# A change to a kernel

A Trainium2 kernel in raw Bass. Each change is traced through the code before it is run; then its result is given, and at the end why.

## The inputs

From the reference program:

~~~python
D_MODEL = 1024
BATCH = 1
SEQ = 512
DEPTH = 1
MEM_LEN = 256
HG_HEADS = 4
HG_DK = 128
HG_DV = 128
HG_WIDTH = HG_HEADS * HG_DV
HG_CHUNK = 64
SG_GROUPS = 4
SG_DIM = 128
SG_WIDTH = SG_GROUPS * SG_DIM
SG_CHUNK = 128
MIX_WIDTH = HG_WIDTH + SG_WIDTH
IN_WIDTH = 4 * HG_WIDTH + 2 * SG_WIDTH
X_HEADS = 4
X_HEAD_DIM = D_MODEL // X_HEADS
D_FF = 2816
ALPHA = (2.0 * DEPTH) ** 0.25
BETA = (8.0 * DEPTH) ** -0.25
LN_EPS = 1e-5
GRID_W = 64
CTX_LEN = 256
D_BRANCH = D_MODEL // 2
NA_HEAD_DIM = 64
NA_HEADS = D_BRANCH // NA_HEAD_DIM
WIN_ROWS = 8
WIN_COLS = 16
Q_COLS = 16
BAND_COLS = min(Q_COLS + WIN_COLS, GRID_W)
SHORT_CONV_W = 3
CONF_CONV_W = 31
N_BRANCH = 3
EPS = 1e-6
NEG_INF = -1e30
A_Q = 0 * D_BRANCH
A_K = 1 * D_BRANCH
A_V = 2 * D_BRANCH
A_Z = 3 * D_BRANCH
B_B = 4 * D_BRANCH
B_C = 5 * D_BRANCH
B_V = 6 * D_BRANCH
B_Z = 7 * D_BRANCH
C_GLU = 8 * D_BRANCH
C_Z = 10 * D_BRANCH
GATES = 11 * D_BRANCH
D_IN = GATES + N_BRANCH * D_MODEL
_drawn_inputs = setup_inputs
def setup_inputs(seed=0):
    out = dict(first_inputs(seed))
    for name, value in second_inputs(seed + 1).items():
        if name != "x":
            out[name + "_2"] = value
    return out
def setup_inputs(seed=0):
    import zlib
    import numpy as np
    out = dict(_drawn_inputs(seed))
    spreads = {}
    factors = {'ln1_b': 3.6,
     'hg_norm_g': 3.753,
     'sg_ln_g': 5.224,
     'sg_ln_b': 8.0,
     'sg_b_s': 3.923,
     'ln2_b': 4.285,
     'mem_ln_g': 8.0,
     'mem_ln_b': 8.0,
     'ln3_b': 4.113,
     'ln4_b': 4.294,
     'ctx_2': 3.162,
     'q_norm_g_2': 8.0,
     'k_norm_g_2': 8.0,
     'rpb_2': 41.192,
     'conv_conf_b_2': 8.0,
     'ln_conf_g_2': 6.695,
     'ln_conf_b_2': 26.2}
    for name, (base, spread) in spreads.items():
        noise = np.random.default_rng([zlib.crc32(name.encode()), seed]).standard_normal(out[name].shape)
        drawn = base * np.exp(spread * noise) if base else spread * noise
        out[name] = __import__('jax').numpy.asarray(drawn.astype(out[name].dtype))
    for name, factor in factors.items():
        out[name] = (out[name] * factor).astype(out[name].dtype)
    return out
~~~

## The kernel

This version passes the check below. Parts that the changes do not touch are left out, as marked.

~~~python
from contextlib import ExitStack
import concourse.bass as bass
import numpy as np
from concourse import mybir
F32 = mybir.dt.float32
F32R = mybir.dt.float32r
I32 = mybir.dt.int32
ACT = mybir.ActivationFunctionType
ALU = mybir.AluOpType
AX = mybir.AxisListType.X
P = 128
T = 512
D = 1024
KD = D // P
# ... lines 15 to 27 left out
HD = 64
# ... lines 29 to 45 left out
S_WOUT = S_MIX + 24
S_MEMK = S_WOUT + KD
S_MEMV = S_MEMK + KD
# ... lines 49 to 113 left out
def hybrid_blocks(nc, stream, ada_in, cond_in, x_in, mem_in, ctx_in, cols_in, const_in, mask_in, rows_in, wst_in, band_in, rpb_in,
                  out):
    with ExitStack() as ctx:
# ... lines 117 to 145 left out
        zsum, rstd = work[:, 0], work[:, 1]
        sq = sb("sq", [P, 2, T])
# ... lines 148 to 228 left out
        zsum_step, n_mean, n_cent, n_sq, n_acc, n_stat, n_std, n_xn, n_hi, n_raw, n_lo = (
            sem(n) for n in ("zsum_step", "n_mean", "n_cent", "n_sq", "n_acc", "n_stat", "n_std", "n_xn",
# ... lines 231 to 255 left out
        m_raw, m_hi_s, m_lo_s, na_conv_b = (sem(n) for n in ("m_raw", "m_hi_s", "m_lo_s", "na_conv_b"))
        out_done = sem("out_done")
        LN_EXP = "natural_log_exp_and_others"
        def inverse_root(chain, dst, src, eps):
            chain.link(nc.scalar.activation(dst, src, ACT.Ln, bias=eps_c[:, eps:eps + 1]))
            return nc.scalar.activation(dst, dst, ACT.Exp, scale=-0.5)
        def result(eng, st, g):
            eng.wait_ge(strip_done, st.n + 1)
            return proj[:, g.slot]
        def split_hi(act, st):
            if isinstance(st.n, int) and st.n >= STRIPS:
                return
            act.wait_ge(raw_in[st.slot], 16 * st.turn + 16)
            ge(act, strip_done, st.n - (RING - 1))
            nc.scalar.activation(w_hi[:, st.slot], raw[:, st.slot], ACT.Copy).then_inc(hi_ready, 1)
        def split_lo(dve, st):
            if isinstance(st.n, int) and st.n >= STRIPS:
                return
            dve.wait_ge(hi_ready, st.n + 1)
            nc.vector.tensor_tensor(w_lo[:, st.slot], raw[:, st.slot], w_hi[:, st.slot].bitcast(F32),
                                    ALU.subtract).then_inc(lo_ready, 1)
        def product(dst, wh, wl, xh, xl, start, stop, moving_weights=False):
            for n, (a, b) in enumerate(((wh, xh), (wh, xl), (wl, xh))):
                if moving_weights:
                    a, b = b, a
                mm = nc.tensor.matmul(dst, a, b, start=start and n == 0, stop=stop and n == 2)
            return mm
        def feature_strip(pe, st, g, xh, xl, first=0, blocks=SB, last=True, order=None, ready=None, n=T, blk0=0):
            pe.wait_ge(lo_ready, st.n + 1)
            if first == 0:
                ge(pe, proj_read[g.slot], g.turn)
            for j, k in enumerate(order or range(blocks)):
                if ready:
                    ready(k)
                at = (blk0 + k) * P
                mm = product(proj[:, g.slot, :n], w_hi[:, st.slot, at:at + P], w_lo[:, st.slot, at:at + P],
                             xh[:, first + k], xl[:, first + k], first == 0 and j == 0, last and j == blocks - 1)
            mm.then_inc(strip_done, 1)
        def strip_pair(pe, st, g, xh, xl, ready, order=None):
            both = ((st, g), (st.plus(1), g.plus(1)))
            pe.wait_ge(lo_ready, st.n + 2)
            for _, gg in both:
                ge(pe, proj_read[gg.slot], gg.turn)
            for j, k in enumerate(order or range(KD)):
                ready(k)
                for s, gg in both:
                    mm = product(proj[:, gg.slot], w_hi[:, s.slot, k * P:(k + 1) * P],
                                 w_lo[:, s.slot, k * P:(k + 1) * P], xh[:, k], xl[:, k], j == 0, j == KD - 1)
                    if j == KD - 1:
                        mm.then_inc(strip_done, 1)
        def token_strip(pe, st, q, groups, xh, xl, ready=None):
            pe.wait_ge(lo_ready, st.n + 1)
            for kk in range(2):
                k = 2 * q + kk
                if ready:
                    ready(k)
                for t, g in enumerate(groups):
                    if k == 0:
                        ge(pe, proj_read[g.slot], g.turn)
                    mm = product(proj[:, g.slot], w_hi[:, st.slot, kk * W5:(kk + 1) * W5],
                                 w_lo[:, st.slot, kk * W5:(kk + 1) * W5], xh[:, k, t * P:(t + 1) * P],
                                 xl[:, k, t * P:(t + 1) * P], k == 0, k == KD - 1, moving_weights=True)
            mm.then_inc(strip_done, 1)
        class Norm:
            def __init__(self, k, ck, n, chunks, src, dst, gain, shift, hi, lo, eps, mean, groups=None):
# ... lines 321 to 329 stand in the diff
                self.groups = groups
        def wout_at(n):
            return Nth(S_WOUT + n), Nth(G_WOUT + n)
        def groups_of(g0):
            return [Nth(g0 + c) for c in range(KD)]
        LN1 = Norm(0, 0, T, KD, h, h, lambda c: col("ln1_g", c), lambda c: col("ln1_b", c), a_hi, a_lo, 0, mean_d,
                   groups_of(G_DOWN1))
        MEMN = Norm(1, 1, M, KD, side, side, lambda c: col("mem_g", c), lambda c: col("mem_b", c), side_hi, side_lo,
                    1, mean_d)
        LN2 = Norm(2, 2, T, KD, h, h, lambda c: col("ln2_g", c), lambda c: col("ln2_b", c), a_hi, a_lo, 0, mean_d,
                   [wout_at(c)[1] for c in range(KD)])
        CTXN = Norm(3, None, M, KD, side, side, lambda c: mod_a[:, 1, c:c + 1], lambda c: modv[:, c, 1:2],
                    side_hi, side_lo, 2, mean_d)
        LN3 = Norm(4, 3, T, KD, h, h, lambda c: col("ln3_g", c), lambda c: col("ln3_b", c), a_hi, a_lo, 0, mean_d,
                   groups_of(G_XO))
        LN4 = Norm(5, 4, T, KD, h, h, lambda c: col("ln4_g", c), lambda c: col("ln4_b", c), None, None, 0, mean_d,
                   groups_of(G_DOWN2))
        MODN = Norm(6, None, T, KD, h, hm, lambda c: mod_a[:, 0, c:c + 1], lambda c: modv[:, c, 0:1], a_hi, a_lo, 2,
                    mean_d)
        CONFN = Norm(7, 5, T, KW, y[:, 2], y[:, 2], lambda c: col("lnc_g", c), lambda c: col("lnc_b", c), None, None,
                     2, mean_w)
        def pe_mean(pe, m):
            if not m.groups:
                pe.wait_ge(zsum_step, m.z0 + 1 + m.chunks)
                nc.tensor.matmul(aux[:, 0, :m.n], m.mean[:], zsum[:, :m.n], start=True, stop=True).then_inc(n_mean, 1)
                return
            pe.wait_ge(zsum_step, m.z0 + m.chunks)
            nc.tensor.matmul(aux[:, 0], m.mean[:], zsum, start=True, stop=False)
            g = m.groups[-1]
            pe.wait_ge(proj_read[g.slot], g.turn + 1)
            nc.tensor.matmul(aux[:, 0], m.mean[:], h[:, KD - 1], start=False, stop=True).then_inc(n_mean, 1)
        def pe_stats(pe, m):
            if m.summed:
                pe.wait_ge(n_acc, m.a0 + m.chunks - 1)
                nc.tensor.matmul(aux[:, 1, :m.n], m.mean[:], rstd[:, :m.n], start=True, stop=True).then_inc(n_stat, 1)
                return
            for c in range(m.chunks):
# ... lines 367 to 375 stand in the diff
                nc.scalar.preload_act_table_set(LN_EXP)
            for c in range(lo, hi or m.chunks):
                if m.ck is None:
                    ready(c)
                else:
                    act.wait_ge(n_cent, 8 * m.ck + c + 1)
                if c >= 2 and m.summed:
                    act.wait_ge(n_acc, m.a0 + max(1, c - 2))
                elif c >= 2:
                    act.wait_ge(n_stat, m.t0 + c - 1)
                nc.scalar.activation(sq[:, c % 2, :m.n], m.src[:, c], ACT.Square,
                                     bias=shift(c) if shift else 0.0).then_inc(n_sq, 1)
        def act_std(act, m, chain):
            act.wait_ge(n_stat, m.t0 + (1 if m.summed else m.chunks))
            inverse_root(chain, rstd[:, :m.n], aux[:, 1, :m.n], m.eps).then_inc(n_std, 1)
        def dve_normalise(dve, m, lo=0, hi=None, before=None):
            if lo == 0:
                dve.wait_ge(n_std, m.k + 1)
            for c in range(lo, m.chunks + 1 if hi is None else hi):
                if c < m.chunks:
                    if before is not None:
                        dve.wait_ge(n_raw, before.r0 + c + 1)
                    nc.vector.scalar_tensor_tensor(m.dst[:, c], m.src[:, c], m.gain(c), rstd[:, :m.n], ALU.mult,
                                                   ALU.mult).then_inc(n_xn, 1)
                if c >= 1 and m.lo is not None:
                    dve.wait_ge(n_hi, m.h0 + c)
                    nc.vector.scalar_tensor_tensor(m.lo[:, c - 1], m.dst[:, c - 1], m.shift(c - 1),
                                                   m.hi[:, c - 1].bitcast(F32), ALU.add,
                                                   ALU.subtract).then_inc(n_lo, 1)
        def act_hi(act, m, lo=0, hi=None):
            for c in range(lo, m.chunks if hi is None else hi):
                act.wait_ge(n_xn, m.c0 + c + 1)
                nc.scalar.activation(m.hi[:, c], m.dst[:, c], ACT.Identity, bias=m.shift(c)).then_inc(n_hi, 1)
        def pool_shift(pool, m):
            for c in range(m.chunks):
                if m.hi is not None:
                    pool.wait_ge(n_lo, m.h0 + c + 1)
                else:
                    pool.wait_ge(n_sq, MODN.c0 + c + 1)
                nc.gpsimd.tensor_scalar(m.dst[:, c], m.dst[:, c], 1.0, m.shift(c), ALU.mult, ALU.add).then_inc(n_raw, 1)
        def pool_squares(pool, m):
            for c in range(1, m.chunks):
                pool.wait_ge(n_sq, m.c0 + c + 1)
                if c > 1:
# ... lines 420 to 425 stand in the diff
            for c in range(m.chunks):
                ready(c)
                pool.wait_ge(zsum_step, m.z0 + 1 + c)
                nc.gpsimd.tensor_tensor(zsum[:, :m.n], zsum[:, :m.n], m.src[:, c], ALU.add).then_inc(zsum_step, 1)
        def pool_residual_sum(pool, m, beside=None):
            ge(pool, n_mean, m.ck)
            nc.gpsimd.memset(zsum, 0.0).then_inc(zsum_step, 1)
            for c in range(KD - 1):
                g = m.groups[c]
                pool.wait_ge(proj_read[g.slot], g.turn + 1)
                pool.wait_ge(zsum_step, m.z0 + 1 + c)
                nc.gpsimd.tensor_tensor(zsum, zsum, h[:, c], ALU.add).then_inc(zsum_step, 1)
                if c == 1 and beside:
                    beside()
        def lo_ready_of(pe, m):
            return lambda k: pe.wait_ge(n_lo, m.h0 + k + 1)
        def dve_residual(dve, s0, g0, factor, per_out=1, before=None):
            if before is not None:
                dve.wait_ge(n_raw, before.r0 + KD)
            with dve.Fori(0, KD // RING) as i:
                for q in range(RING):
                    for j in range(per_out):
                        st = Nth(s0 + q * per_out + j, RING * per_out, i)
                        split_lo(dve, st.plus(3))
                    g = Nth(g0 + q, RING, i)
                    res = result(dve, st, g)
                    hc = h[:, bass.ds(RING * i + q, 1)].rearrange("p a t -> p (a t)")
                    nc.vector.scalar_tensor_tensor(hc, res, factor, hc, ALU.mult,
                                                   ALU.add).then_inc(proj_read[g.slot], 1)
        def act_splits(act, s0, n):
            assert n % RING == 0
            with act.Fori(0, n // RING) as i:
                for q in range(RING):
                    split_hi(act, Nth(s0 + 3 + q, RING, i))
        def pe_ffn(pe, s0, g0, ready, pair=False):
            def two(i, first):
                if first and pair:
                    strip_pair(pe, Nth(s0), Nth(g0), a_hi, a_lo, ready)
                for j in range(2 if first and pair else 0, 4):
                    feature_strip(pe, Nth(s0 + j, 4, i), Nth(g0 + j, 4, i), a_hi, a_lo,
                                  ready=ready if first and j == 0 else None)
            two(0, True)
            with pe.Fori(1, KF // 2) as i:
                two(i, False)
        def pe_down(pe, s0, g0, hid0):
            with pe.Fori(0, KD // RING) as i:
                for q in range(RING):
                    for j in range(DOWN_STRIPS):
                        if q == 0:
                            pe.wait_ge(hid_l, hid0 + min(KF, SB * (j + 1)))
                        feature_strip(pe, Nth(s0 + q * DOWN_STRIPS + j, RING * DOWN_STRIPS, i), Nth(g0 + q, RING, i),
                                      hid_hi, hid_lo, first=SB * j, blocks=min(SB, KF - SB * j),
                                      last=(j == DOWN_STRIPS - 1))
        def act_ffn(act, s0, g0):
            def two(i, first):
                for j in range(4):
                    st, g = Nth(s0 + j, 4, i), Nth(g0 + j, 4, i)
                    split_hi(act, st.plus(3))
                    if j % 2 == 0:
                        res = result(act, st, g)
                        if not first:
                            act.wait_ge(proj_read[g.plus(1).slot], g.plus(1).turn)
                        nc.scalar.activation(sq[:, j // 2], res, ACT.Silu).then_inc(proj_read[g.slot], 1)
                    else:
                        act.wait_ge(proj_read[g.slot], g.turn + 1)
                        hc = hid_hi[:, bass.ds(2 * i + j // 2, 1)].rearrange("p a t -> p (a t)") if not first \
# ... lines 492 to 496 left out
        def dve_ffn(dve, s0, g0, hid0):
            def two(i, first):
                for j in range(4):
                    st, g = Nth(s0 + j, 4, i), Nth(g0 + j, 4, i)
                    split_lo(dve, st.plus(3))
                    if j % 2:
# ... lines 503 to 505 left out
                        nc.vector.tensor_tensor(work[:, j // 2], sq[:, j // 2], res,
# ... lines 507 to 534 left out
        def dve_down_ada(dve):
            for a in range(ADA_STRIPS):
# ... lines 537 to 539 left out
                if a % DOWN_STRIPS == DOWN_STRIPS - 1:
                    hc = h[:, a // DOWN_STRIPS]
                    nc.vector.scalar_tensor_tensor(hc, result(dve, st, g), 0.5 / ALPHA, hc, ALU.mult,
                                                   ALU.add).then_inc(proj_read[g.slot], 1)
        def dve_ada_bias(dve):
            dve.wait_ge(ada_step, 2 * ADA_STRIPS)
            nc.vector.tensor_tensor(modv[:], modv[:], col("b_ada", 0, 3 * KD).unsqueeze(2).to_broadcast(
                [P, 3 * KD, 2]), ALU.add).then_inc(ada_out, 1)
        def act_only_splits(act, s0, lo, hi):
            for n in range(lo, hi):
                split_hi(act, Nth(s0 + n + 3))
        def dve_only_splits(dve, s0, lo, hi):
            for n in range(lo, hi):
                split_lo(dve, Nth(s0 + n + 3))
# ... lines 554 to 762 left out
        def dve_mix(dve, chain):
# ... lines 764 to 768 left out
            def gating(gg):
# ... lines 770 to 773 left out
                nc.vector.tensor_tensor(dst, dst, rows[:, 2, gg * P:(gg + 1) * P].unsqueeze(1).to_broadcast(
                    [P, TB, P]), ALU.add).then_inc(v_out, 1)
                dve.wait_ge(v_out, 2 * gg + 1)
                nc.vector.tensor_tensor(su[:, gg], su[:, gg], aux[:, gg], ALU.mult).then_inc(v_out, 1)
            for i in range(24):
                st, g = Nth(S_MIX + i), Nth(G_MIX + i)
                split_lo(dve, st.plus(3))
                if i < 4:
                    dve.wait_ge(m_sig, i + 1)
                    nc.vector.tensor_scalar(md[:, i], md[:, i], lbv[:, 5, i:i + 1], lbv[:, 4, i:i + 1], ALU.mult,
                                            ALU.add).then_inc(m_f, 1)
                    dve.wait_ge(proj_read[g.slot], g.turn + 1)
                    nc.vector.tensor_scalar(mk[:, i], mk[:, i], lbv[:, 5, i:i + 1], None, ALU.mult).then_inc(m_k, 1)
                if i == 4:
                    dve.wait_ge(m_lf, 1)
                    dve.wait_ge(m_fresh, 2)
                    for hd in range(HH):
                        nc.vector.tensor_tensor_scan(mb[:, hd], work[:, 0], md[:, hd], 0.0, ALU.mult,
                                                     ALU.add).then_inc(m_b, 1)
# ... lines 793 to 825 left out
                if i == 17:
                    state = mk[:, 0:3].rearrange("p c (h d) -> p c h d", h=HH)
                    for cc in range(TB - 1):
# ... lines 829 to 831 left out
                        else:
                            dve.wait_ge(i_state, 4 * cc - 3)
                            for hd in range(HH):
                                nc.vector.scalar_tensor_tensor(state[:, cc, hd], state[:, cc - 1, hd],
                                                               decay[:, hd, cc:cc + 1],
                                                               aux[:, cc, hd * P:(hd + 1) * P], ALU.mult,
                                                               ALU.add).then_inc(i_state, 1)
# ... lines 839 to 864 left out
        def pool_mix(pool):
# ... lines 866 to 882 left out
            for n in range(2):
# ... lines 884 to 886 left out
                nc.gpsimd.tensor_tensor(sv[:], sv[:], rows[:, n].unsqueeze(1).to_broadcast([P, TB, W5]),
                                        (ALU.mult, ALU.add)[n]).then_inc(v_gain, 1)
# ... lines 889 to 899 left out
        def pe_memkv(pe, lo, hi):
            for n in range(lo, hi):
                if n < KD:
                    feature_strip(pe, Nth(S_MEMK + n), Nth(G_MEMK + n), side_hi, side_lo, n=M,
                                  ready=lo_ready_of(pe, MEMN) if n == 0 else None)
                else:
                    half = (n - KD) // 4
                    token_strip(pe, Nth(S_MEMK + n), n % 4, [Nth(G_MEMV + MB * half + t) for t in range(MB)],
                                side_hi, side_lo)
        def act_memkv(act, lo, hi):
            for n in range(lo, hi):
                st = Nth(S_MEMK + n)
                if n:
                    split_hi(act, st.plus(3))
                if n < KD:
                    g = Nth(G_MEMK + n)
                    nc.scalar.activation(memk[:, n], result(act, st, g)[:, :M],
                                         ACT.Copy).then_inc(proj_read[g.slot], 1)
                elif n % 4 == 3:
                    half = (n - KD) // 4
                    for t in range(MB):
                        g = Nth(G_MEMV + MB * half + t)
                        nc.scalar.activation(memv[:, t, half * W5:(half + 1) * W5], result(act, st, g),
                                             ACT.Copy).then_inc(proj_read[g.slot], 1)
# ... lines 924 to 967 left out
        def dve_attention(dve, chain):
# ... lines 969 to 978 left out
            def take(u):
# ... lines 980 to 982 left out
                lo, hi = dst
                g = Nth(G_PV + u)
                nc.vector.tensor_tensor(lo, proj[:, g.slot].rearrange("p (d t) -> p d t", d=2), hi.bitcast(F32),
# ... lines 986 to 990 left out
            dve_only_splits(dve, S_CTXK, 0, KW)
# ... lines 992 to 1059 left out
        def pe_ctxv(pe, lo, hi):
            for n in range(lo, hi):
# ... lines 1062 to 1076 left out
        def pe_na(pe, i, first):
# ... lines 1078 to 1100 left out
            def values_of_pair(u):
# ... lines 1102 to 1105 left out
                for b in range(4):
                    for n in range(2):
                        lo = HD * n
                        v = vband[:, 2 * cb + b, lo:lo + HD] if b < 2 else cv_c[:, b - 2, lo:lo + HD]
                        mm = nc.tensor.matmul(aux[lo:lo + HD, 3, cb * P:(cb + 1) * P], v,
# ... lines 1111 to 1229 left out
        CONV_TAPS = {2: 5, 3: 5, 4: 4, 5: 2, 6: 3, 7: 4, 8: 4, 9: 4}
# ... lines 1231 to 1235 left out
        def dve_conv(dve, c, step, chain):
# ... lines 1237 to 1242 left out
            t0 = sum(n for s, n in CONV_TAPS.items() if s < step)
            for tap in range(t0, t0 + CONV_TAPS[step]):
                src = glu[:, tap:tap + T]
                if tap == 0:
                    ins = nc.vector.tensor_scalar(dst, src, wtap[:, 0:1], wtap[:, TAPS:TAPS + 1], ALU.mult, ALU.add)
                else:
                    ins = nc.vector.scalar_tensor_tensor(dst, src, wtap[:, tap:tap + 1], dst, ALU.mult, ALU.add)
# ... lines 1250 to 1253 left out
        def dve_na(dve, i, first, chain):
            link = chain.link
            def top(u):
# ... lines 1257 to 1260 left out
                link(nc.vector.tensor_tensor(aux[:, u % 2, :M], aux[:, u % 2, :M], bias[:, u % 2, kind], ALU.add))
# ... lines 1262 to 1267 left out
            for j in range(NA_STRIPS):
# ... lines 1269 to 1300 left out
                if j == 10:
# ... lines 1302 to 1311 left out
                    for k in (1, 2):
                        link(nc.vector.scalar_tensor_tensor(acc, cv[:, k:k + T], wtap[:, TAPS + 1 + k:TAPS + 2 + k],
                                                            acc, ALU.mult, ALU.add))
# ... lines 1315 to 1325 left out
        def pool_na(pool, i, first):
# ... lines 1327 to 1336 left out
            for hd in range(2):
                for kind in range(3):
                    tab = btab[:, hd].rearrange("p (r m) -> p r m", m=RPB_W)[:, :, BIAS_AT + BIAS_OFF[kind]:
                                                                             BIAS_AT + BIAS_OFF[kind] + BAND]
                    nc.gpsimd.tensor_tensor(bias[:, hd, kind].rearrange("p (r m) -> p r m", m=BAND), tab,
                                            band[:, kind].rearrange("p (r m) -> p r m", m=BAND),
                                            ALU.add).then_inc(b_ready, 1)
# ... lines 1344 to 1381 left out
        def dve_merge(dve, i, first, chain, fill=None):
            link = chain.link
            for q in range(RING):
                n = RING * i + q
                for j in range(MERGE_STRIPS):
# ... lines 1387 to 1392 left out
                    for br in ((0, 1), (2,))[j - 3]:
# ... lines 1394 to 1400 left out
                        if br == 1:
                            link(nc.vector.tensor_tensor(mrg[:, 1], gate[:, 0], gate[:, 1], ALU.add))
                        if br == 2:
                            nc.vector.tensor_tensor(mrg[:, 0], mrg[:, 1], gate[:, 2], ALU.add).then_inc(m_raw, 1)
# ... lines 1405 to 1423 left out
                    load(s, t, 1)
        @block.gpsimd
        def _(pool):
            for dst, value in ((ones_full, 1.0), (mean_d, 1.0 / D), (mean_w, 1.0 / W5), (mean_p, 1.0 / P)):
                nc.gpsimd.memset(dst[:], value).then_inc(const_set, 1)
            for n, value in enumerate((LN_EPS / ALPHA ** 2, LN_EPS, EPS, 0.0)):
                nc.gpsimd.memset(eps_c[:, n:n + 1], value).then_inc(const_set, 1)
            pool.wait_ge(hid_l, KF)
            pool_residual_sum(pool, LN1)
            pool.wait_ge(in_cols, 16)
            pool_shift(pool, LN1)
            pool_mix(pool)
            pool.wait_ge(mix_lo, HH)
            pool.wait_ge(mix_lo_pool, HH)
            pool.dma_start(side[:], mem_in).then_inc(in_mem, 16)
            pool_sum(pool, MEMN, lambda c: pool.wait_ge(in_mem, 16) if c == 0 else None)
            pool_residual_sum(pool, LN2, beside=lambda: pool_squares(pool, MEMN))
            pool_shift(pool, LN2)
            pool.wait_ge(n_lo, MEMN.h0 + KD)
            pool.dma_start(side[:], ctx_in).then_inc(in_ctx, 16)
            pool_squares(pool, CTXN)
            pool_residual_sum(pool, LN3)
            pool_shift(pool, LN3)
            pool.wait_ge(hid_l, 2 * KF)
            pool_residual_sum(pool, LN4)
            pool_shift(pool, LN4)
            pool.wait_ge(n_lo, MODN.h0 + KD)
            nc.gpsimd.memset(cv[:], 0.0).then_inc(b_edge, 1)
            nc.gpsimd.memset(glu[:], 0.0).then_inc(b_edge, 1)
            pool.dma_start(band[:].rearrange("p k t -> p (k t)"), band_in).then_inc(in_band, 16)
            pool.wait_ge(in_band, 16)
            pool.wait_ge(ck_ready, 1)
            for t in range(MB):
                g = Nth(G_CTXV + t)
                pool.wait_ge(proj_read[g.slot], g.turn + 1)
            pool_na(pool, 0, True)
            with pool.Fori(1, KW) as i:
                pool_na(pool, i, False)
            pool_sum(pool, CONFN, lambda c: pool.wait_ge(na_conv, c + 1))
        @block.scalar
        def _(act):
            chain = Chain(act, act_step)
            act.dma_start(cols[:], cols_in).then_inc(in_cols, 16)
            act.dma_start(consts[:].rearrange("p a t -> p (a t)"), const_in).then_inc(in_const, 16)
            nc.scalar.preload_act_table_set(LN_EXP)
            act.wait_ge(const_set, 8)
            split_hi(act, Nth(0))
            for c in range(KD):
                act.wait_ge(in_x[c // 2], 16)
                nc.scalar.activation(a_hi[:, c], h[:, c], ACT.Copy).then_inc(x_hi, 1)
            split_hi(act, Nth(1))
            split_hi(act, Nth(2))
            act.wait_ge(lb_max, 2)
            nc.scalar.activation(lbv[:, 1:3], lbv[:, 1:3], ACT.Exp).then_inc(lb_exp, 1)
            act_ffn(act, S_FFN1, G_FFN1)
            act_down_ada(act)
            act_squares(act, LN1)
            act_std(act, LN1, chain)
            act_hi(act, LN1)
            act_mix(act, chain)
            for n in range(KD):
                act_only_splits(act, S_WOUT, n + 1, n + 2)
                if n == 3:
                    act_squares(act, MEMN)
                if n == 5:
# ... lines 1489 to 1498 stand in the diff
            act_memkv(act, 14, 16)
            for n in range(KD):
                st, g = Nth(S_XQ + n), Nth(G_XQ + n)
                split_hi(act, st.plus(3))
                nc.scalar.activation(xq[:, n], result(act, st, g), ACT.Copy,
                                     scale=float(2 * P) ** -0.5).then_inc(proj_read[g.slot], 1)
                if n == 1:
                    act_squares(act, CTXN, ready=lambda c: act.wait_ge(in_ctx, 16), hi=4)
                if n == 2:
                    act_squares(act, CTXN, ready=lambda c: act.wait_ge(in_ctx, 16), lo=4)
                if n == 4:
                    act_std(act, CTXN, chain)
                if 4 <= n < 8:
                    act_hi(act, CTXN, *MEM_HI_PARTS[n - 4])
            act_attention(act)
            act_ctxk_norm(act, chain)
            act_only_splits(act, S_XO, 0, KD)
            act_squares(act, LN3)
            act_only_splits(act, S_CTXV, 0, 2)
            act_std(act, LN3, chain)
            act_only_splits(act, S_CTXV, 2, 4)
            act_ctxv_take(act)
            act_hi(act, LN3)
            act_ffn(act, S_FFN2, G_FFN2)
            act_splits(act, S_DOWN2, DOWN_STRIPS * KD)
            act_squares(act, LN4)
            act_std(act, LN4, chain)
            act_squares(act, MODN, ready=lambda c: act.wait_ge(n_xn, LN4.c0 + c + 1), shift=LN4.shift)
            act_std(act, MODN, chain)
            act_hi(act, MODN)
            act_na(act, 0, True, chain)
            with act.Fori(1, KW) as i:
                chain.enter(2, i - 1)
                act_na(act, i, False, chain)
                chain.leave(KW - 1)
            def split_y(b):
                for k in range(KW):
                    if b == 2:
                        act.wait_ge(y_c, k + 1)
                    else:
                        act.wait_ge((na_ya, na_yb)[b], KW)
                    nc.scalar.activation(y_hi[:, KW * b + k], y[:, b, k], ACT.Copy).then_inc(y_hi_s, 1)
            def conf_silu():
                act_std(act, CONFN, chain)
                for c in range(KW):
                    act.wait_ge(n_xn, CONFN.c0 + c + 1)
                    nc.scalar.activation(y[:, 2, c], y[:, 2, c], ACT.Silu,
                                         bias=CONFN.shift(c)).then_inc(y_silu, 1)
            nc.scalar.activation(zc[:], zc[:], ACT.Silu).then_inc(y_silu, 1)
            act_squares(act, CONFN)
            act.wait_ge(u_pv, UN * KW)
            act.wait_ge(na_conv, KW)
            act_merge(act, 0, True, [lambda: (split_y(0), conf_silu()), lambda: (split_y(1), split_y(2)),
                                     lambda: None])
            with act.Fori(1, KD // RING) as i:
                act_merge(act, i, False)
            for n in range(KD):
                split_hi(act, Nth(S_WO + n + 3))
                g = Nth(G_WO + n)
                act.wait_ge(proj_read[g.slot], g.turn + 1)
                act.dma_start(out[n], h[:, n]).then_inc(out_done, 16)
            act.wait_ge(out_done, 16 * KD)
        @block.vector
        def _(dve):
            chain = Chain(dve, dve_step)
            link = chain.link
            dve.wait_ge(in_cols, 16)
            a, b = col("lb", 0, HH), col("lb", HH, HH)
            link(nc.vector.tensor_tensor(lbv[:, 0], a, b, ALU.max))
            nc.vector.tensor_tensor(lbv[:, 1], a, lbv[:, 0], ALU.subtract).then_inc(lb_max, 1)
            nc.vector.tensor_tensor(lbv[:, 2], b, lbv[:, 0], ALU.subtract).then_inc(lb_max, 1)
            link(nc.vector.tensor_scalar(qg8[:], col("qn_g"), float(HD) ** -0.5, None, ALU.mult))
            split_lo(dve, Nth(0))
            for c in range(KD):
                dve.wait_ge(x_hi, c + 1)
                nc.vector.tensor_tensor(a_lo[:, c], h[:, c], a_hi[:, c].bitcast(F32), ALU.subtract).then_inc(x_lo, 1)
            split_lo(dve, Nth(1))
            split_lo(dve, Nth(2))
            dve.wait_ge(lb_exp, 1)
            link(nc.vector.tensor_tensor(lbv[:, 3], lbv[:, 1], lbv[:, 2], ALU.add))
            link(nc.vector.reciprocal(lbv[:, 6], lbv[:, 3]))
            link(nc.vector.tensor_tensor(lbv[:, 4], lbv[:, 1], lbv[:, 6], ALU.mult))
            link(nc.vector.tensor_scalar(lbv[:, 5], lbv[:, 4], -1.0, 1.0, ALU.mult, ALU.add))
            dve_ffn(dve, S_FFN1, G_FFN1, 0)
            dve_down_ada(dve)
            dve_centre(dve, LN1)
            dve_normalise(dve, LN1)
            dve_ada_bias(dve)
            dve_mix(dve, chain)
            dve.wait_ge(n_raw, LN1.r0 + KD)
            for n in range(KD):
                st, g = wout_at(n)
                nc.vector.scalar_tensor_tensor(h[:, n], result(dve, st, g), 1.0 / ALPHA, h[:, n], ALU.mult,
                                               ALU.add).then_inc(proj_read[g.slot], 1)
                split_lo(dve, st.plus(4))
                if n == 3:
# ... lines 1595 to 1603 stand in the diff
            dve.wait_ge(ada_out, 1)
            for which in range(2):
                nc.vector.scalar_tensor_tensor(mod_a[:, which], modv[:, KD:2 * KD, which], 1.0, col("norm_g", 0, KD),
                                               ALU.add, ALU.mult).then_inc(mod_ready, 1)
            dve_only_splits(dve, S_MEMK, 14, 16)
            for n in range(KD):
                split_lo(dve, Nth(S_XQ + n + 3))
                if n == 4:
                    dve.wait_ge(mod_ready, 2)
                if 4 <= n < 8:
                    dve_normalise(dve, CTXN, *MEM_PARTS[n - 4])
            dve_attention(dve, chain)
            dve_ctxk_norm(dve)
            dve_residual(dve, S_XO, G_XO, 1.0 / ALPHA, before=LN2)
            dve_centre(dve, LN3)
            dve_only_splits(dve, S_CTXV, 0, 2)
            dve_only_splits(dve, S_CTXV, 2, 4)
            dve_normalise(dve, LN3)
            dve_ffn(dve, S_FFN2, G_FFN2, KF)
            dve_residual(dve, S_DOWN2, G_DOWN2, 0.5 / ALPHA, DOWN_STRIPS, before=LN3)
            dve_centre(dve, LN4)
            dve_normalise(dve, LN4)
            dve_normalise(dve, MODN, before=LN4)
            dve_na(dve, 0, True, chain)
            with dve.Fori(1, KW) as i:
                chain.enter(NA_LINKS, i - 1)
                dve_na(dve, i, False, chain)
                chain.leave(KW - 1)
            def split_y(b):
                for k in range(KW):
                    dve.wait_ge(y_hi_s, KW * b + k + 1)
                    nc.vector.tensor_tensor(y_lo[:, KW * b + k], y[:, b, k], y_hi[:, KW * b + k].bitcast(F32),
                                            ALU.subtract).then_inc(y_lo_s, 1)
            def conf_end():
                dve_normalise(dve, CONFN)
                for c in range(KW):
                    dve.wait_ge(y_silu, c + 2)
                    nc.vector.tensor_tensor(y[:, 2, c], y[:, 2, c], zc[:, c], ALU.mult).then_inc(y_c, 1)
            dve_centre(dve, CONFN)
            dve_merge(dve, 0, True, chain, [lambda: (split_y(0), conf_end()), lambda: (split_y(1), split_y(2)),
                                            lambda: None])
            with dve.Fori(1, KD // RING) as i:
                chain.enter(RING, i - 1)
                dve_merge(dve, i, False, chain)
                chain.leave(KD // RING - 1)
            for n in range(KD):
                st, g = Nth(S_WO + n), Nth(G_WO + n)
                split_lo(dve, st.plus(3))
                nc.vector.scalar_tensor_tensor(h[:, n], result(dve, st, g), modv[:, 2 * KD + n, 0:1], h[:, n],
                                               ALU.mult, ALU.add).then_inc(proj_read[g.slot], 1)
        @block.tensor
        def _(pe):
            pe.wait_ge(const_set, 8)
            pe_ffn(pe, S_FFN1, G_FFN1, lambda k: pe.wait_ge(x_lo, k + 1))
            pe_down(pe, S_DOWN1, G_DOWN1, 0)
            pe_mean(pe, LN1)
            pe_stats(pe, LN1)
            pe.wait_ge(in_const, 16)
            pe_mix(pe)
            mix_ready = lambda k: pe.wait_ge(mix_lo, k - HH + 1) if k >= HH else pe.wait_ge(mix_lo_pool, k + 1)
            strip_pair(pe, *wout_at(0), mix_h, mix_l, mix_ready, order=MIX_ORDER)
            for n in range(2, KD):
                if n == 6:
                    pe_stats(pe, MEMN)
                feature_strip(pe, *wout_at(n), mix_h, mix_l)
# ... lines 1669 to 1678 stand in the diff
                if n == 3:
                    pe_stats(pe, CTXN)
            pe_attention(pe)
            pe_ctxk_norm(pe)
            for u in range(UNITS - RING, UNITS):
                g = Nth(G_PV + u)
                pe.wait_ge(proj_read[g.slot], g.turn + 1)
            with pe.Fori(0, KD // RING) as i:
                for q in range(RING):
                    feature_strip(pe, Nth(S_XO + q, RING, i), Nth(G_XO + q, RING, i), a_hi, a_lo)
            pe_mean(pe, LN3)
            pe_ctxv(pe, 0, 2)
            pe_stats(pe, LN3)
            pe_ctxv(pe, 2, 4)
            pe_ffn(pe, S_FFN2, G_FFN2, lo_ready_of(pe, LN3), pair=True)
            pe_down(pe, S_DOWN2, G_DOWN2, KF)
            pe_mean(pe, LN4)
            pe_stats(pe, LN4)
            pe_stats(pe, MODN)
            pe_na(pe, 0, True)
            with pe.Fori(1, KW) as i:
                pe_na(pe, i, False)
            pe_mean(pe, CONFN)
            pe_merge(pe, 0, True, [lambda: pe_stats(pe, CONFN), lambda: None, lambda: None])
            with pe.Fori(1, KD // RING) as i:
                pe_merge(pe, i, False)
            for n in range(KD):
                feature_strip(pe, Nth(S_WO + n), Nth(G_WO + n), m_hi, m_lo,
                              ready=(lambda k: pe.wait_ge(m_lo_s, k + 1)) if n == 0 else None)
def feature_major(w):
    k, n = w.shape
    return w.reshape(k // P, P, n // P, P).transpose(2, 1, 0, 3).reshape(n // P, P, k)
def token_major(w):
    return w.reshape(4, 2, P, W5).transpose(0, 2, 1, 3).reshape(4, P, 2 * W5)
def down_strips(w):
    blocks = feature_major(w)
    return np.pad(blocks, ((0, 0), (0, 0), (0, DOWN_STRIPS * SB * P - F_FF))).reshape(
        KD, P, DOWN_STRIPS, SB * P).transpose(0, 2, 1, 3).reshape(KD * DOWN_STRIPS, P, SB * P)
def vector_cols(v):
    return v.reshape(-1, P).T
def weight_stream(i):
    def ffn(tag):
        gate, up = feature_major(i[tag + "_w_gate"][0]), feature_major(i[tag + "_w_up"][0])
        return [np.stack([gate, up], 1).reshape(2 * KF, P, SB * P), down_strips(i[tag + "_w_down"][0])]
    w_in = i["w_in"][0]
    q, fz, iv, g, u, v = (w_in[:, n * W5:(n + 1) * W5] for n in range(6))
    parts = ffn("ffn1")
    parts += [feature_major(fz), feature_major(q), token_major(iv), token_major(v), feature_major(u),
              feature_major(g)]
    parts += [feature_major(i["w_out"][0])]
    w_v = i["xa_w_v"][0]
    w2 = i["w_in_2"][0]
    part = [w2[:, n * W5:(n + 1) * W5] for n in range(11)]
    parts += [feature_major(i["xa_w_k"][0]), token_major(w_v[:, :W5]), token_major(w_v[:, W5:]),
              feature_major(i["xa_w_q"][0]), feature_major(part[1]), feature_major(i["xa_w_o"][0]),
              token_major(part[2])]
    parts += ffn("ffn2")
    na = [feature_major(part[n]) for n in (8, 9, 1, 0, 2)]
    z = feature_major(part[10])
    zero = np.zeros_like(z[:, :, :4 * P])
    na += [np.concatenate([z[:, :, :4 * P], zero], 2), np.concatenate([z[:, :, 4 * P:], zero], 2)]
    na += [feature_major(part[n]) for n in (3, 4, 5, 6, 7)]
    parts += [np.stack(na, 1).reshape(KW * NA_STRIPS, P, SB * P)]
    gates = [feature_major(w2[:, 11 * W5 + n * D:11 * W5 + (n + 1) * D]) for n in range(3)]
    oa, ob, oc = (feature_major(i["w_out_" + n + "_2"][0]) for n in "abc")
    parts += [np.stack(gates + [np.concatenate([oa, ob], 2), np.concatenate([oc, np.zeros_like(oc)], 2)],
# ... lines 1745 to 1812 left out
~~~

## The check

Each version is built for the chip and then run in the instruction-level simulator with its race detector on. The run must end, and the outputs must be finite and agree with the reference within bounds. A version can fail by a data race, a semaphore race, a deadlock, NaN or inf, wrong values, a read of memory that it has not written, or a refusal by the build. The simulator fills memory that was never written with NaN and refuses most reads of bytes that still belong to an earlier tile.

## Change 1, to the kernel above

~~~diff
--- before.py
+++ after.py
@@ -321,9 +321,9 @@
                 self.k, self.ck, self.n, self.chunks, self.src, self.dst = k, ck, n, chunks, src, dst
                 self.gain, self.shift, self.hi, self.lo, self.eps, self.mean = gain, shift, hi, lo, eps, mean
                 self.c0 = 8 * k
-                self.summed = k in (1, 3)
-                self.a0 = {1: 0, 3: 7}.get(k)
-                self.t0 = (0, 8, 9, 17, 18, 26, 34, 42)[k]
+                self.summed = k in (1, 2, 3)
+                self.a0 = {1: 0, 2: 7, 3: 14}.get(k)
+                self.t0 = (0, 8, 9, 10, 11, 19, 27, 35)[k]
                 self.h0 = {0: 0, 1: 8, 2: 16, 3: 24, 4: 32, 6: 40}.get(k)
                 self.r0 = {0: 0, 2: 8, 4: 16, 5: 24}.get(k)
                 self.z0 = (0, 8, 17, 25, 33, 41)[ck or 0]
@@ -367,9 +367,9 @@
                 pe.wait_ge(n_sq, m.c0 + c + 1)
                 nc.tensor.matmul(aux[:, 1, :m.n], m.mean[:], sq[:, c % 2, :m.n], start=(c == 0),
                                  stop=(c == m.chunks - 1)).then_inc(n_stat, 1)
-        def dve_centre(dve, m):
+        def dve_centre(dve, m, lo=0, hi=None):
             dve.wait_ge(n_mean, m.ck + 1)
-            for c in range(m.chunks):
+            for c in range(lo, m.chunks if hi is None else hi):
                 nc.vector.tensor_tensor(m.src[:, c], m.src[:, c], aux[:, 0, :m.n], ALU.subtract).then_inc(n_cent, 1)
         def act_squares(act, m, ready=None, shift=None, lo=0, hi=None):
             if lo == 0:
@@ -420,6 +420,12 @@
                     pool.wait_ge(n_acc, m.a0 + c - 1)
                 nc.gpsimd.tensor_tensor(rstd[:, :m.n], sq[:, 0, :m.n] if c == 1 else rstd[:, :m.n],
                                         sq[:, c % 2, :m.n], ALU.add).then_inc(n_acc, 1)
+        def dve_add_squares(dve, m, lo, hi):
+            for c in range(lo, hi):
+                dve.wait_ge(n_sq, m.c0 + c + 1)
+                if c > 1:
+                    dve.wait_ge(n_acc, m.a0 + c - 1)
+                nc.vector.tensor_tensor(rstd, sq[:, 0] if c == 1 else rstd, sq[:, c % 2], ALU.add).then_inc(n_acc, 1)
         def pool_sum(pool, m, ready):
             ge(pool, n_mean, m.ck)
             nc.gpsimd.memset(zsum[:, :m.n], 0.0).then_inc(zsum_step, 1)
@@ -1489,10 +1495,12 @@
                     act_std(act, MEMN, chain)
                 if n >= 6:
                     act_hi(act, MEMN, 4 * (n - 6), 4 * (n - 5))
-            act_squares(act, LN2)
-            act_memkv(act, 0, 3)
+            act_squares(act, LN2, hi=6)
+            act_memkv(act, 0, 2)
+            act_squares(act, LN2, lo=6)
+            act_memkv(act, 2, 5)
             act_std(act, LN2, chain)
-            act_memkv(act, 3, 6)
+            act_memkv(act, 5, 6)
             for n in range(KD):
                 act_hi(act, LN2, n, n + 1)
                 act_memkv(act, 6 + n, 7 + n)
@@ -1595,9 +1603,15 @@
                     dve_centre(dve, MEMN)
                 if n >= 6:
                     dve_normalise(dve, MEMN, 4 * (n - 6), (4, KD + 1)[n - 6])
-            dve_centre(dve, LN2)
-            dve_only_splits(dve, S_MEMK, 1, 3)
-            dve_only_splits(dve, S_MEMK, 3, 6)
+            dve_centre(dve, LN2, 0, 4)
+            dve_add_squares(dve, LN2, 1, 2)
+            dve_centre(dve, LN2, 4, 6)
+            dve_add_squares(dve, LN2, 2, 3)
+            dve_centre(dve, LN2, 6, 8)
+            dve_add_squares(dve, LN2, 3, 6)
+            dve_only_splits(dve, S_MEMK, 1, 2)
+            dve_add_squares(dve, LN2, 6, 8)
+            dve_only_splits(dve, S_MEMK, 2, 6)
             for n in range(KD):
                 dve_normalise(dve, LN2, n, n + 1 + n // (KD - 1))
                 dve_only_splits(dve, S_MEMK, 6 + n, 7 + n)
@@ -1669,10 +1683,9 @@
                 if n == 3:
                     pe_mean(pe, MEMN)
             pe_mean(pe, LN2)
-            pe_memkv(pe, 0, 3)
+            pe_memkv(pe, 0, 5)
             pe_stats(pe, LN2)
-            pe_memkv(pe, 3, 6)
-            pe_memkv(pe, 6, 16)
+            pe_memkv(pe, 5, 16)
             for n in range(KD):
                 feature_strip(pe, Nth(S_XQ + n), Nth(G_XQ + n), a_hi, a_lo,
                               ready=lo_ready_of(pe, LN2) if n == 0 else None)
~~~

### Trace

1. Hunks in order.
 - `Norm`: LN2 (k=2) becomes `summed`; `a0` is 7 for LN2 and 14 for CTXN; `t0` is renumbered (`n_acc`, `n_stat`).
 - `dve_centre`: gains `lo`, `hi` (`n_cent`, `aux[:, 0]`, `h`).
 - `dve_add_squares`: new; DVE adds `sq` into `rstd` and increments `n_acc`.
 - ACT: LN2 squares split 0..5 and 6..7, with `act_memkv` cut at 2 and 5.
 - DVE: LN2 centring interleaved with adds; split ranges become 1..2 and 2..6.
 - PE: five memory strips before `pe_stats(LN2)`, eleven after it.

2. Do the renumbered constants match the increments? `pe_stats` gives one `n_stat` increment when summed, else one per chunk. LN1 runs 0..8, MEMN to 9, LN2 to 10, CTXN to 11, LN3 to 19, LN4 to 27, MODN to 35; CONFN starts at 35. The tuple `(0, 8, 9, 10, 11, 19, 27, 35)` agrees, and program order on PE is the same. For `n_acc`, chunks 1..7 give seven increments: MEMN ends at 7, LN2 at 14, CTXN at 21. PE waits for `m.a0 + m.chunks - 1`, that is 7, 14 and 21. The counts hold.

3. Can ACT and DVE lock each other in the first six squares? DVE centres 0..3, so `n_cent` is 20. ACT squares 0 and 1, so `n_sq` is 18. Add 1 waits 18 and raises `n_acc` to 8. ACT chunk 2 needs `n_cent` 19 and `n_acc` 8, chunk 3 needs 20 and 8; both go. DVE centres 4 and 5 (`n_cent` 22), then add 2 waits `n_sq` 19 and `n_acc` 8 and gives 9. ACT chunk 4 needs `n_acc` 9. DVE centres 6 and 7 (24). Add 3 needs `n_sq` 20 and `n_acc` 9, giving 10; ACT chunk 5 needs `n_acc` 10; add 4 needs `n_sq` 21; add 5 needs 22. Every wait points backwards, and `n_acc` ends at 12.

4. Can the tail lock with the weight ring? After square 5, ACT runs `act_memkv(act, 0, 2)`: strip 0's result, then the split of S_MEMK+4, then strip 1's result. Strips up to S_MEMK+3 are already split: ACT's last `act_only_splits(S_WOUT, 8, 9)` gives S_WOUT+11 and DVE's `st.plus(4)` at n=7 gives the same strip, S_MEMK being S_WOUT+8. So PE can run strips 0 to 3 without new splits. DVE's `dve_only_splits(dve, S_MEMK, 1, 2)` is the low split of S_MEMK+4, and its high half comes from ACT at n=1, before ACT's squares 6 and 7. Square 6 waits `n_acc` 11 and square 7 waits 12, both already reached at add 5. Add 6 waits `n_sq` 23 and add 7 waits 24. Thus `n_acc` reaches 14.

5. Does PE's fifth strip before the statistics need anything later than them? Strip 4 needs `lo_ready` of S_MEMK+4, met in step 4. If its proj slot is the one strip 0 used, the copy at ACT n=0 frees it. `pe_stats(LN2)` then needs `n_acc` 14. ACT meanwhile takes strips 2, 3 and 4, splitting S_MEMK+5, +6 and +7; the `strip_done` bound concerns strips 1, 2 and 3 if RING is 4. `act_std(LN2)` follows and waits `n_stat` 10. DVE's split range 2..6 ends with S_MEMK+8, whose high half ACT makes at n=5, after `act_std`. Nothing before `act_std` needs that low half: PE strips 0..4 and its stats precede it. After it, strip 5 finds S_MEMK+5 split. From n=6 the alternation of `act_hi`, `act_memkv` and DVE normalise is the old one. No cycle appears.

6. Is each reuse of `sq` ordered? Add 1 reads `sq[:, 0]` and `sq[:, 1]`; chunks 2 and 3 wait for `n_acc` 8. Chunk 4 overwrites slot 0, last read by add 2 (9); chunk 7 overwrites slot 1, last read by add 5 (12). Chunk 0 comes after MEMN's adds, because ACT passed `act_std(MEMN)`, which follows PE's wait for `n_acc` 7. CTXN's chunk 0 comes after `act_std(LN2)`, behind `n_acc` 14.

7. Is `rstd` free when add 1 writes it? MEMN's reciprocal is read there by DVE's normalise. The Trainium skill warns that consecutive VectorE instructions do not make a same-engine read-after-write safe, so completion counts matter. Add 1 waits `n_sq` 18, and ACT issued those squares after `act_hi(MEMN)`, which waited `n_xn` for all eight chunks. The old readers have therefore completed. Each later in-place add waits its predecessor's `n_acc`, covering the read-after-write. PE reads after 14, ACT rewrites after `n_stat`, and Pool's CTXN adds follow `pool_shift(LN2)`, which waits all LN2 `n_lo`.

8. `n_acc` now has two incrementing engines. Can one engine's increment satisfy the other's wait? DVE's eighth follows PE's wait for 7 through `n_stat`, `act_std(MEMN)` and `n_sq`. Pool's fifteenth follows PE's wait for 14 through `n_stat`, `n_std` and `n_lo` in `pool_shift(LN2)`; ACT's waits up to 12 precede `act_std(LN2)`. The phases do not overlap.

9. Is the wider statistic legal? `rstd` is 512 columns of fp32 into `aux[:, 1]`, one 2 KiB bank; the Trainium skill's PSUM page limits a matmul output to one bank. One matmul with start and stop both set overwrites it. The earlier reader of `aux[:, 1]`, MEMN's `act_std`, precedes LN2's squares on ACT; `inverse_root` links its Ln, and the Exp's `n_std` is met before DVE proceeds. DVE's adds use SBUF operands over all partitions. Is the sum right? The mean matmul over the sum of eight squares equals the accumulated eight matmuls apart from rounding.

10. Centring in pieces: each call repeats the wait for `n_mean` 3, already met, and chunks 0..7 each appear once. Squares 6 and 7 skip the table preload, and the intervening memkv activations are Copy; the Trainium skill says copy is filler in every set. Split order on both engines remains ascending.

11. Weighing: no fault found. The riskiest new access is DVE's first write of `rstd` with the shared `n_acc`; `dve.wait_ge(n_sq, m.c0 + c + 1)`, behind ACT's MEMN work, closes it. The left-out lines could hold another use of `n_acc` or `n_stat`, but the printed counts leave no room for one. The forecast is a pass.

Verdict before the run: it passes the check (chance of passing: 91 in 100).

### Result

The version passed the check. It also gave the right result on a Trainium2 chip.

## Why change 1 passed

A near version deadlocked:

~~~text
DeadlockException: Deadlock detected!
simulate(): machine quiescent with 16 timeline(s) still parked — deadlock:
  core 0 I-1021: parked on SemWait { wait: SyncWait { sync_type: semaphore, id: 134, ant_name: Some("n_acc"), wait_mode: sem_ge_imm, wait_value: Some(8), wait_reg: None }, receive_overhead_ns: 8 }
  core 0 I-279: parked on SemWait { wait: SyncWait { sync_type: semaphore, id: 140, ant_name: Some("n_lo"), wait_mode: sem_ge_imm, wait_value: Some(17), wait_reg: None }, receive_overhead_ns: 35 }
[cut]
~~~

From that version to this one:

~~~diff
--- before.py
+++ after.py
@@ -368,7 +368,7 @@
                 nc.tensor.matmul(aux[:, 1, :m.n], m.mean[:], sq[:, c % 2, :m.n], start=(c == 0),
                                  stop=(c == m.chunks - 1)).then_inc(n_stat, 1)
-        def dve_centre(dve, m):
+        def dve_centre(dve, m, lo=0, hi=None):
             dve.wait_ge(n_mean, m.ck + 1)
-            for c in range(m.chunks):
+            for c in range(lo, m.chunks if hi is None else hi):
                 nc.vector.tensor_tensor(m.src[:, c], m.src[:, c], aux[:, 0, :m.n], ALU.subtract).then_inc(n_cent, 1)
         def act_squares(act, m, ready=None, shift=None, lo=0, hi=None):
@@ -1496,6 +1496,8 @@
                 if n >= 6:
                     act_hi(act, MEMN, 4 * (n - 6), 4 * (n - 5))
-            act_squares(act, LN2)
-            act_memkv(act, 0, 5)
+            act_squares(act, LN2, hi=6)
+            act_memkv(act, 0, 2)
+            act_squares(act, LN2, lo=6)
+            act_memkv(act, 2, 5)
             act_std(act, LN2, chain)
             act_memkv(act, 5, 6)
@@ -1602,9 +1604,13 @@
                 if n >= 6:
                     dve_normalise(dve, MEMN, 4 * (n - 6), (4, KD + 1)[n - 6])
-            dve_centre(dve, LN2)
-            for n in range(1, 5):
-                dve_only_splits(dve, S_MEMK, n, n + 1)
-                dve_add_squares(dve, LN2, 2 * n - 1, min(2 * n + 1, KD))
-            dve_only_splits(dve, S_MEMK, 5, 6)
+            dve_centre(dve, LN2, 0, 4)
+            dve_add_squares(dve, LN2, 1, 2)
+            dve_centre(dve, LN2, 4, 6)
+            dve_add_squares(dve, LN2, 2, 3)
+            dve_centre(dve, LN2, 6, 8)
+            dve_add_squares(dve, LN2, 3, 6)
+            dve_only_splits(dve, S_MEMK, 1, 2)
+            dve_add_squares(dve, LN2, 6, 8)
+            dve_only_splits(dve, S_MEMK, 2, 6)
             for n in range(KD):
                 dve_normalise(dve, LN2, n, n + 1 + n // (KD - 1))
~~~

The easiest place to break is the mutual wait between ACT's squares and DVE's adds. ACT's chunk 2 runs `act.wait_ge(n_acc, m.a0 + max(1, c - 2))`, which is 7 + 1 = 8, and only DVE's first LN2 add gives 8.

In the near version DVE ran `dve_only_splits(dve, S_MEMK, n, n + 1)` before that add. With n = 1 this is `split_lo` of S_MEMK+4, which waits `hi_ready`. Its high half is made by `act_memkv` at n = 1, and there `act_memkv(act, 0, 5)` stood behind the whole of `act_squares(act, LN2)`. ACT waited for DVE and DVE for ACT. The message's I-1021, parked on `n_acc` 8, is that ACT wait. I-279 on `n_lo` 17 is likely Pool's `pool_shift(pool, LN2)`, held up downstream.

The line that keeps this version right is `dve_add_squares(dve, LN2, 1, 2)`, with adds 2 to 5, ahead of `dve_only_splits(dve, S_MEMK, 1, 2)`. Chunks 2 to 5 need `n_acc` 8, 8, 9, 10, and the adds reach 12. ACT then makes the high half of S_MEMK+4 before squares 6 and 7, which need 11 and 12. The rule comes from the code: in-order queues must have no cycle of waits.

The trace in hindsight. The forecast was right. Steps 3 and 4 decided it: adds 1 to 5 precede DVE's low split of S_MEMK+4, `n_acc` stands at 12, and S_MEMK+4's high half precedes squares 6 and 7. The near version's `n_acc` 8 is the value step 3 gives for chunk 2. 

The `strip_done` bound in step 5 rests on a guess, "if RING is 4", and its proj slot remark on an unprinted slot map. Step 11 grants that left-out lines could hold another use of `n_acc` or `n_stat`, and sets it aside on the printed counts alone. The passing check settles these for the simulated program, and the chip run gave the right result.

To carry over. When partial sums move to an engine that also splits weights, put the two queues side by side. Check that no split whose high half comes later on the other queue stands before an add which that queue already awaits.
